# A change to a kernel

A Trainium2 kernel in raw Bass. Each change is traced through the code before it is run; then its result is given, and at the end why.

## The inputs

From the reference program:

~~~python
D_MODEL = 1024
BATCH = 1
SEQ = 1024
DEPTH = 1
CHUNK = 64
D_MIX = D_MODEL
D_MLSTM = D_MIX // 2
D_POOL = D_MIX - D_MLSTM
N_MLSTM_HEADS = 4
HEAD_DIM = D_MLSTM // N_MLSTM_HEADS
POOL_WINDOWS = (2, 4, 8, 16)
N_POOL_GROUPS = len(POOL_WINDOWS)
POOL_GROUP_DIM = D_POOL // N_POOL_GROUPS
CONV_WIDTH = 4
D_FF = 4 * D_MODEL
OFF_Q = 0
OFF_K = OFF_Q + D_MLSTM
OFF_V = OFF_K + D_MLSTM
OFF_G = OFF_V + D_MLSTM
OFF_O = OFF_G + 2 * N_MLSTM_HEADS
OFF_P = OFF_O + D_MLSTM
D_IN = OFF_P + D_POOL
ALPHA = (2.0 * DEPTH) ** 0.25
BETA = (8.0 * DEPTH) ** -0.25
LN_EPS = 1e-5
_first_inputs = first_inputs
_narrow_inputs = first_inputs
N_META = 16
Q_BLOCK = 128
D_CONV = 512
CONV_WIDTH_2 = 31
N_HEADS = 8
QK_NOPE = 64
QK_ROPE = 32
V_HEAD = 64
D_ATTN = N_HEADS * V_HEAD
Q_LORA = 384
KV_LORA = 256
ROPE_THETA = 10000.0
D_MIX_2 = D_CONV + D_ATTN
D_IN_2 = 2 * D_CONV + Q_LORA + KV_LORA + QK_ROPE
D_FF_2 = 2816
FFN_CONV_WIDTH = 3
EPS = 1e-6
NEG = -1e30
D_MIX_3 = 2 * D_MODEL
def setup_inputs(seed=0):
    out = dict(first_inputs(seed))
    for name, value in second_inputs(seed + 1).items():
        if name != "x":
            out[name + "_2"] = value
    for name, value in third_inputs(seed + 2).items():
        if name != "x":
            out[name + "_3"] = value
    return out
def setup_inputs(seed=0):
    import zlib
    import numpy as np
    out = dict(_drawn_inputs(seed))
    spreads = {}
    factors = {}
    for name, (base, spread) in spreads.items():
        noise = np.random.default_rng([zlib.crc32(name.encode()), seed]).standard_normal(out[name].shape)
        drawn = base * np.exp(spread * noise) if base else spread * noise
        out[name] = __import__('jax').numpy.asarray(drawn.astype(out[name].dtype))
    for name, factor in factors.items():
        out[name] = (out[name] * factor).astype(out[name].dtype)
    return out
~~~

## The kernel

This version passes the check below. Parts that the changes do not touch are left out, as marked.

~~~python
from contextlib import ExitStack
import numpy as np
import concourse.bass as bass
from concourse import mybir
P = 128
S = 1024
D = 1024
DC = D // P
META = 16
WIDE = 1044
F32, F32R = mybir.dt.float32, mybir.dt.float32r
ACT, ALU, AX = mybir.ActivationFunctionType, mybir.AluOpType, mybir.AxisListType
ALPHA = 2.0 ** 0.25
LN_EPS, EPS = 1e-5, 1e-6
BLOCKS = 8
TWO = [(0, 512), (512, 512)]
THREE = [(0, 348), (348, 348), (696, 348)]
FFN2 = [(14, 342), (356, 342), (698, 342)]
H1, FF1 = 4, 32
OFF_G, OFF_O, OFF_P = 1536, 1544, 2056
CONV1 = 4
H2, QK, NOPE, ROPE = 8, 96, 64, 32
CONV2, FF2, CONV3 = 31, 22, 3
# ... lines 24 to 30 stand in the diff
N_TILES = -(-N_BLOCKS // BLOCKS)
VECTORS = [
    ("w_conv", CONV1 * 8), ("hn_g", 4), ("pool_scale", 4), ("ln1_g", 8), ("ln1_b", 8), ("ln2_g", 8), ("ln2_b", 8),
    ("mix_norm_g_2", 8), ("q_norm_g_2", 3), ("kv_norm_g_2", 2), ("conv_w_2", CONV2 * 4), ("conv_b_2", 4),
    ("conv_ln_g_2", 4), ("conv_ln_b_2", 4), ("conv_out_g_2", 4), ("attn_out_g_2", 4), ("ffn_norm_g_2", 8),
    ("ffn_conv_w_2", CONV3 * 44), ("ffn_conv_b_2", 44), ("final_norm_g_2", 8), ("pre_norm_g_3", 8), ("b_a2_3", 4),
    ("a_ln_g_3", 8), ("a_ln_b_3", 8), ("b_norm_g_3", 8), ("post_norm_g_3", 8),
]
VCOL = {}
for _name, _n in VECTORS:
    VCOL[_name] = sum(n for _, n in VECTORS[:len(VCOL)])
N_VEC = sum(n for _, n in VECTORS)
class Stream:
    def __init__(self, sem, name, base=0):
        self.sem, self.name, self.base, self.count = sem, name, base, 0
class Product:
    def __init__(self, key, first, width, cols, slot, freed):
        self.key, self.first, self.width, self.cols = key, first, width, cols
        self.slot, self.freed, self.done, self.tiles = slot, (slot, freed), None, 0
class Lane:
    def __init__(self, e, own):
        self.e, self.own, self.tail, self.seen = e, own, None, {}
    def wait_ge(self, stream, value):
        if self.seen.get(stream.name, 0) < value:
            self.seen[stream.name] = value
            self.e.wait_ge(stream.sem, stream.base + value)
    def settle(self):
        if self.tail is not None:
            self.wait_ge(*self.tail)
    def mark(self, ins, inc):
        if isinstance(inc, Product):
            ins.then_inc(inc.slot.sem, 1)
            self.tail = inc.freed
            return
        stream = inc or self.own
        ins.then_inc(stream.sem, 1)
        stream.count += 1
        self.tail = (stream, stream.count)
    def tt(self, out, a, b, op, inc=None):
        self.mark(self.e.tensor_tensor(out, a, b, op), inc)
    def ts(self, out, a, s1, s2, op0, op1, inc=None):
        if s2 is None:
            self.mark(self.e.tensor_scalar(out, a, s1, None, op0), inc)
        else:
            self.mark(self.e.tensor_scalar(out, a, s1, s2, op0, op1), inc)
    def stt(self, out, a, s, b, op0, op1, inc=None):
        self.mark(self.e.scalar_tensor_tensor(out, a, s, b, op0, op1), inc)
    def scan(self, out, a, b, first, op0, op1, inc=None):
        self.mark(self.e.tensor_tensor_scan(out, a, b, first, op0, op1), inc)
    def reduce(self, out, a, op, inc=None, negate=False):
        self.mark(self.e.tensor_reduce(out, a, AX.X, op, negate=negate), inc)
    def reciprocal(self, out, a, inc=None):
        self.mark(self.e.reciprocal(out, a), inc)
    def dcopy(self, out, a, inc=None):
        self.mark(self.e.tensor_copy(out, a), inc)
    def memset(self, out, value, inc=None):
        self.mark(self.e.memset(out, value), inc)
    def act(self, out, a, func, bias=0.0, scale=1.0, accum=None, inc=None):
        if accum is None:
            self.mark(self.e.activation(out, a, func, bias=bias, scale=scale), inc)
        else:
            self.mark(self.e.activation(out, a, func, bias=bias, scale=scale, accum_out=accum), inc)
    def copy(self, out, a, inc=None):
        self.mark(self.e.copy(out, a), inc)
    def mm(self, products, inc, transpose=False):
        for out, lhsT, rhs, start, stop in products:
            if transpose:
                ins = self.e.transpose(out, lhsT, rhs)
            else:
                ins = self.e.matmul(out, lhsT, rhs, start=start, stop=stop, skip_group_check=True)
        self.mark(ins, inc)
    def dma(self, out, in_, inc):
        self.e.dma_start(out, in_).then_inc(inc.sem, 16)
        inc.count += 16
def advance(steps, n):
    for _ in range(n):
        if next(steps, None) is None:
            return
def drain(steps):
    for _ in steps:
# ... lines 111 to 117 left out
class Core:
    def __init__(self, nc, ctx, dram):
# ... lines 120 to 130 left out
        self.products, self.finished, self.at = {}, [], {}
        self.cast_next, self.load_next = 0, 0
        self.x_plain = self.same_place("x_plain", [P, 2, DC, WIDE])
# ... lines 134 to 162 left out
    def real(self, m):
        return self.res[:, m, META:META + S]
    def claim(self, key, width, cols, parts=1):
        before = []
# ... lines 167 to 175 left out
        self.products[key] = p
# ... lines 177 to 179 left out
    def product(self, t, key, chunks, hi, lo, pieces, ready, parts=1):
        p, before = self.claim(key, len(pieces), pieces[0][1], parts)
# ... lines 182 to 185 left out
        for i, (t0, m) in enumerate(pieces):
            for k in range(len(chunks)):
# ... lines 188 to 205 left out
                if last and last_k:
                    p.tiles = self.tiles_done
                    p.done = (self.pe_products, self.pe_products.count)
# ... lines 209 to 211 left out
        before = []
# ... lines 213 to 219 left out
        self.products[key] = p
# ... lines 221 to 227 left out
    def close(self, t, ins, p, used):
# ... lines 229 to 233 left out
        if p:
            p.tiles, p.done = self.tiles_done, (self.pe_products, self.pe_products.count)
# ... lines 236 to 317 left out
class HalfNorm:
# ... lines 319 to 346 left out
    def dve_root(self, v, u, root, tmp, eps):
        v.wait_ge(self.guess, u + 1)
        self.k.root_newton(v, root, tmp, self.k.ps[:, 6 + u % 2, :], D, eps)
    def dve_scale(self, v, u, k, x, gain, root):
        v.stt(x, x, self.k.column(gain, k), root, ALU.mult, ALU.mult, inc=self.scaled)
class Mixer1:
# ... lines 353 to 498 left out
    def act_products(self, a, name):
        k = self.k
        for p in k.since(self.act_at, name):
# ... lines 502 to 505 left out
            a.wait_ge(*p.done)
# ... lines 507 to 560 left out
    def act(self, a):
# ... lines 562 to 581 left out
        a.wait_ge(*k.products["pool", 3].done)
# ... lines 583 to 642 left out
                self.dve_pools(v, ("weigh", n))
                pr = self.prob[:, (n % 2) * 512:(n % 2) * 512 + w]
                v.wait_ge(self.exped, n + 1)
                if t0 == j * P:
                    v.tt(pr[:, 0:P], pr[:, 0:P], k.upper[:, :], ALU.mult)
                    v.settle()
                v.wait_ge(self.score, n + 1)
                v.tt(pr, pr, ps[:, 4 + i % 2, 0:w], ALU.mult, inc=self.weighted)
                n += 1
            sl = slice(half * 512, (half + 1) * 512)
            v.wait_ge(self.spread_out, 4 * h + 4)
            v.wait_ge(self.size_den, 2 * h + half + 1)
            v.tt(self.floor[:, sl], self.hbuf[:, sl], self.floor[:, sl], ALU.max)
            v.settle()
            v.reciprocal(self.floor[:, sl], self.floor[:, sl])
            v.settle()
            v.tt(self.hbuf[:, sl], ps[:, 6, :], self.floor[:, sl], ALU.mult, inc=self.h_half)
        h_all = self.hbuf[:, 0:S]
        v.wait_ge(self.h_mean, h + 1)
        v.tt(h_all, h_all, self.floor[:, 0:S], ALU.subtract, inc=self.h_centred)
        self.dve_pools(v, ("mean", h))
        v.wait_ge(self.h_guess, h + 1)
        k.root_newton(v, halves_of(self.m_bc[:, 0:S]), halves_of(self.prob[:, 0:S]), ps[:, 6:8, :], P, LN_EPS)
        v.stt(h_all, h_all, k.column("hn_g", h), self.m_bc[:, 0:S], ALU.mult, ALU.mult)
        v.settle()
        v.wait_ge(*k.products["o", h].freed)
        v.tt(self.mix[:, h, 0:S], h_all, self.o_sig[h % 2][:, 0:S], ALU.mult, inc=self.mixed)
        self.dve_pools(v, ("root", h))
    def dve(self, v):
        k, ps, work = self.k, self.k.ps, self.work
        self.dve_at = [0]
        v.memset(k.tiny[:, 0:1], LN_EPS)
        v.memset(k.tiny[:, 1:2], EPS)
        v.memset(k.tiny[:, 2:3], 1.0)
        v.memset(k.ones[:, :], 1.0, inc=k.ones_set)
        for c in range(8):
            v.wait_ge(self.x_rounded, c + 1)
            v.tt(k.x_lo[:, c, 0:S], k.res[:, c, 0:S], k.x_hi[:, c, 0:S].bitcast(F32), ALU.subtract, inc=self.x_ready)
        gts = work[:, 5, 0:S]
        i_row, f_row, l_row, e_row = work[0:4, 5, 0:S], work[0:4, 6, 0:S], work[0:4, 0, 0:S], work[0:4, 1, 0:S]
        one_row, A = work[0:4, 2, 0:S], work[0:4, 3, 0:S]
        B, M, AM = self.row_b[0:4, 0:S], self.row_m[0:4, 0:S], self.row_am[0:4, 0:S]
        p = k.products["gates",]
        v.memset(one_row, 1.0)
        v.wait_ge(self.small, 48)
        v.wait_ge(*p.done)
        v.ts(halves_of(gts[0:36, :]), k.view(p, slice(0, 36)), self.gate_bias[0:36, :], None, ALU.add, None, inc=p)
        v.settle()
        v.dcopy(f_row, gts[32:36, :])
        v.settle()
        v.stt(e_row, f_row, -1.0, f_row, ALU.mult, ALU.max, inc=self.size_f)
        for x in (self.q_in, self.k_in):
            v.memset(x[:, 0:3], 0.0)
        v.wait_ge(self.softplus, 1)
        v.settle()
        v.stt(l_row, f_row, 0.0, e_row, ALU.min, ALU.subtract)
        v.settle()
        v.scan(A, one_row, l_row, 0.0, ALU.mult, ALU.add)
        v.settle()
        v.tt(B, i_row, A, ALU.subtract, inc=self.rows)
        v.settle()
        v.scan(M, one_row, B, 0.0, ALU.mult, ALU.max, inc=self.rows)
        v.settle()
        v.tt(AM, A, M, ALU.add, inc=self.rows)
        v.wait_ge(self.b_turned, 1)
        v.dcopy(self.b_cols[:, :, :], ps[:, 4, 0:32].rearrange("p (j h) -> p j h", h=H1), inc=self.b_ready)
        self.dve_prepare(v, 0)
        for h in range(H1):
            self.dve_attend(v, h)
            self.dve_pools(v, ("head", h + 1))
            if h + 1 < H1:
                self.dve_prepare(v, h + 1)
        v.settle()
        for i, c in enumerate(self.ORDER):
            v.wait_ge(self.m_rounded, i + 1)
            if c < 4:
                v.tt(k.x_lo[:, c, 0:S], self.mix[:, c, 0:S], k.x_hi[:, c, 0:S].bitcast(F32), ALU.subtract, inc=self.m_ready)
            else:
                g = c - 4
                v.stt(halves_of(k.x_lo[:, c, 0:S]), ps[:, 4 + 2 * (g % 2):6 + 2 * (g % 2), :], k.column("pool_scale", g),
# ... lines 723 to 729 stand in the diff
        self.kept = ExitStack()
        self.total2 = core.sbuf("squares_2", [P, WIDE], ctx=self.kept)
        with ExitStack() as ctx:
            with ExitStack() as inner:
                self.h_hi = core.sbuf("h1_hi", [P, 6, S], F32R, ctx=inner)
                self.h_lo = core.sbuf("h1_lo", [P, 6, S], F32R, ctx=inner)
                self.tmp = core.sbuf("h1_tmp", [P, 2, S], ctx=inner)
                self.total = core.sbuf("total_1", [P, S], ctx=inner)
            plain = core.sbuf("h1_plain", [P, 2, 6, S], ctx=ctx)
        halves = lambda part, slot: [plain[:, part, slot, 512 * i:512 * i + 512] for i in range(2)]
        self.mean, self.root, self.root_tmp, *self.squares = halves(1, 4) + halves(1, 5) + halves(0, 4)
        own = [h for part in range(2) for slot in (2, 3) for h in halves(part, slot)]
        self.mean2, self.root2, self.root_tmp2, self.squares2, self.part2 = own[0], own[1], own[2], own[3:6], own[6:8]
        self.x_again = [s(f"x_landed{i}") for i in range(4)]
        self.x1_rounded, self.x1_ready = s("x1_rounded"), s("x1_ready")
        self.h_squared, self.h_rounded, self.h_ready = s("hidden_squared"), s("hidden_rounded"), s("hidden_ready")
        self.events = [(j, 0) for j in range(4)] + [(j, 1) for j in range(4)] + [(j, None) for j in range(4, FF1)]
        self.event = {e: i for i, e in enumerate(self.events)}
        self.meta, self.edge_rounded, self.edge_ready = s("meta_landed"), s("edge_rounded"), s("edge_ready")
        self.edge_square, self.x2_rounded, self.x2_ready = s("edge_square"), s("x2_rounded"), s("x2_ready")
        self.x2_square, self.x2_total, self.h0_spilled = s("x2_square"), s("x2_total"), s("h0_spilled")
    def sp(self, d):
        k, dram = self.k, self.k.dram
        k.load(d, k.at["mixed"][0])
        d.wait_ge(self.mixer.m_ready, 8)
        for i in range(4):
            d.dma(k.res[:, 2 * i:2 * i + 2, META:META + S], dram["x"][2 * i:2 * i + 2].rearrange("k p t -> p k t"), self.x_again[i])
        k.load(d, k.at["norm 2"][0])
        d.wait_ge(*k.products["ff1", FF1 - 1, None].done)
        d.dma(k.res[:, :, 0:META], dram["meta"], self.meta)
        for i in range(2):
            k.load(d, k.at["apply 2", i][0])
            d.wait_ge(self.meta, 16)
            d.wait_ge(self.x2_ready, 8 * i + 8)
            c0, c1 = (0, META + 512) if i == 0 else (META + 512, WIDE)
            d.dma(dram["spill_2"][:, :, c0:c1], k.res[:, :, c0:c1], self.h0_spilled)
    def h_done(self, j):
        return self.event[(j, 1) if j < 4 else (j, None)] + 1
    def pe_out(self, t, i):
        m_ready = self.mixer.m_ready
        for m in range(8):
            yield from self.k.product(t, ("out1", i, m), [block_of("w_out", c, m * P) for c in self.ORDER],
                                      lambda c: self.k.x_hi[:, self.ORDER[c], :], lambda c: self.k.x_lo[:, self.ORDER[c], :],
                                      TWO[i:i + 1], lambda c, _: [(m_ready, c + 1)])
    def pe_hidden(self, t, j, half):
# ... lines 775 to 782 stand in the diff
                                      TWO if half is None else TWO[half:half + 1], lambda c, i: [(self.h_ready, self.h_done(ks[c]))])
    def pe_norm(self, t, u, squares, fill, n, name):
        i = u % 2
        self.norm.pe_sum(t, u, self.total[:, 512 * i:512 * i + 512])
        advance(fill, n[0])
        self.k.label(("sum " + name, i))
        advance(fill, n[1])
        self.k.label(("mean " + name, i))
        for c in range(8):
            advance(fill, n[1])
            self.k.label(("square " + name, i, c))
            self.norm.pe_square(t, u, c, squares[c % 3])
        for c in range(8):
            advance(fill, n[2])
            self.k.label(("apply " + name, i, c))
    def pe(self, t):
        k = self.k
        k.label("mixed")
        drain(self.pe_out(t, 0))
        k.label("out1")
        fill = self.pe_out(t, 1)
        self.pe_norm(t, 0, self.squares, fill, self.NORM1[0], "1")
        drain(fill)
        k.label(("apply 1", 0))
        def rows(half):
            for j in range(4):
                yield from self.pe_hidden(t, j, half)
        fill = rows(0)
        self.pe_norm(t, 1, self.squares, fill, self.NORM1[1], "1")
        drain(fill)
        k.label(("apply 1", 1))
        drain(rows(1))
        k.label(("group", 0))
        for g in range(FF1 // 4 - 1):
            for j in range(4 * g + (4 if g == 0 else 2), 4 * g + 6):
                drain(self.pe_hidden(t, j, None))
            drain(self.pe_project(t, g))
            k.label(("group", g + 1))
        for j in range(FF1 - 2, FF1):
            drain(self.pe_hidden(t, j, None))
        k.label("norm 2")
        drain(self.pe_project(t, 7, 0))
        k.label("project 7")
        fill = self.pe_project(t, 7, 1)
        for i in range(2):
            self.pe_norm(t, 2 + i, self.squares2, fill, self.NORM2, "2")
            drain(fill)
            k.label(("apply 2", i))
    def act_products(self, a, name):
        k = self.k
        for p in k.since(self.act_at, name):
            if p.key[0] != "ff1":
                k.cast(a, p.tiles)
                continue
            _, j, half = p.key
            e = self.event[j, half]
            r = self.tmp[:, j % 2, :] if half is None else self.tmp[:, j % 2, 512 * half:512 * half + 512]
            h = self.h_hi[:, j % 6, :] if half is None else self.h_hi[:, j % 6, 512 * half:512 * half + 512]
            k.cast(a, p.tiles)
            a.wait_ge(*p.done)
            a.wait_ge(self.h_ready, e - 1)
# ... lines 844 to 850 stand in the diff
        i, cols = u % 2, slice(512 * (u % 2), 512 * (u % 2) + 512)
        self.norm.act_mean(a, u, mean)
        self.act_products(a, ("sum " + name, i))
        self.act_products(a, ("mean " + name, i))
        for c in range(8):
            self.norm.act_square(a, u, c, self.k.real(c)[:, cols], squares)
            self.act_products(a, ("square " + name, i, c))
        self.norm.act_guess(a, u, root, eps)
        for c in range(8):
            a.wait_ge(self.norm.scaled, 8 * u + c + 1)
            apply(c, cols, self.k.real(c)[:, cols])
            self.act_products(a, ("apply " + name, i, c))
    def act(self, a):
        k = self.k
        self.act_at = [len(k.finished[:k.at["mixed"][1]])]
        def apply_1(c, cols, x):
            a.act(x, x, ACT.Identity, bias=k.column("ln1_b", c))
            a.settle()
            a.wait_ge(*k.products["out1", cols.start // 512, 7].done)
            a.copy(k.x_hi[:, c, cols], x, inc=self.x1_rounded)
        self.act_products(a, "out1")
        for i in range(2):
            self.act_norm(a, i, self.squares, self.mean, self.root, "1", LN_EPS, apply_1)
            self.act_products(a, ("apply 1", i))
        for g in range(FF1 // 4):
            self.act_products(a, ("group", g))
        self.act_products(a, "norm 2")
        a.wait_ge(self.meta, 16)
        a.wait_ge(*k.products["ff1", FF1 - 1, None].done)
        for c in range(8):
            a.act(k.x_hi[:, c, 0:META], k.res[:, c, 0:META], ACT.Copy, scale=k.column("mix_norm_g_2", c), inc=self.edge_rounded)
        a.act(self.part2[0][:, 0:8 * META].rearrange("p (k t) -> p k t", k=8), k.res[:, :, 0:META], ACT.Square, inc=self.edge_square)
        self.act_products(a, "project 7")
        def apply_2(c, cols, x):
            a.act(x, x, ACT.Identity, bias=k.column("ln2_b", c))
            a.settle()
            a.act(k.x_hi[:, c, META + cols.start:META + cols.stop], x, ACT.Copy, scale=k.column("mix_norm_g_2", c), inc=self.x2_rounded)
            n = 8 * (cols.start // 512) + c
            if c == 0:
                a.wait_ge(self.edge_ready, 9)
                a.act(self.total2[:, META + cols.start:META + cols.stop], x, ACT.Square, inc=self.x2_square)
            else:
                a.wait_ge(self.x2_total, 7 * (n // 8) + max(c - 2, 0))
                a.act(self.part2[c % 2], x, ACT.Square, inc=self.x2_square)
        for i in range(2):
            self.act_norm(a, 2 + i, self.squares2, self.mean2, self.root2, "2", LN_EPS, apply_2)
            self.act_products(a, ("apply 2", i))
    def dve_products(self, v, name):
        k = self.k
        for p in k.since(self.dve_at, name):
            if p.key[0] == "out1":
                _, i, m = p.key
                cols = slice(512 * i, 512 * i + 512)
                x = k.real(m)[:, cols]
                v.wait_ge(*p.done)
                v.wait_ge(self.x_again[m // 2], 32)
                v.stt(x, x, ALPHA, k.ps[:, p.first, 0:512], ALU.mult, ALU.add, inc=p)
                self.dve_total(v, i, m)
            elif p.key[0] == "ff1":
                _, j, half = p.key
                e = self.event[j, half]
                cols = slice(0, S) if half is None else slice(512 * half, 512 * half + 512)
                r = self.tmp[:, j % 2, cols]
                v.wait_ge(*p.freed)
                v.tt(r, r, r, ALU.mult, inc=self.h_squared)
                v.wait_ge(self.h_rounded, e + 1)
                v.tt(self.h_lo[:, j % 6, cols], r, self.h_hi[:, j % 6, cols].bitcast(F32), ALU.subtract, inc=self.h_ready)
            else:
                _, g, m, half = p.key
                v.wait_ge(*p.done)
                v.settle()
                if half is None:
                    x = k.real(m)
                    v.stt(halves_of(x), halves_of(x), ALPHA if g == 0 else 1.0, k.view(p), ALU.mult, ALU.add, inc=p)
                else:
                    x = k.real(m)[:, 512 * half:512 * half + 512]
                    v.stt(x, x, 1.0, k.ps[:, p.first, 0:512], ALU.mult, ALU.add, inc=p)
                    self.dve_total(v, half, m)
    def dve_total(self, v, i, m):
        if m:
            cols = slice(512 * i, 512 * i + 512)
            v.settle()
            v.tt(self.total[:, cols], self.k.real(0)[:, cols] if m == 1 else self.total[:, cols], self.k.real(m)[:, cols], ALU.add,
                 inc=self.norm.total if m == 7 else None)
    def dve_norm(self, v, u, mean, root, tmp, name, gain, eps, split):
        i, cols = u % 2, slice(512 * (u % 2), 512 * (u % 2) + 512)
        x = lambda c: self.k.real(c)[:, cols]
        v.settle()
        self.dve_products(v, ("sum " + name, i))
        self.dve_products(v, ("mean " + name, i))
        for c in range(8):
            self.norm.dve_centre(v, u, c, x(c), mean)
            self.dve_products(v, ("square " + name, i, c))
        v.settle()
        self.norm.dve_root(v, u, root, tmp, eps)
        self.norm.dve_scale(v, u, 0, x(0), gain, root)
        for c in range(8):
            if c < 7:
                self.norm.dve_scale(v, u, c + 1, x(c + 1), gain, root)
            split(c, cols, x(c))
            self.dve_products(v, ("apply " + name, i, c))
    def dve(self, v):
        k = self.k
        self.dve_at = [k.at["mixed"][1]]
        def split_1(c, cols, x):
            v.wait_ge(self.x1_rounded, 8 * (cols.start // 512) + c + 1)
            v.tt(k.x_lo[:, c, cols], x, k.x_hi[:, c, cols].bitcast(F32), ALU.subtract, inc=self.x1_ready)
        self.dve_products(v, "out1")
        for i in range(2):
            self.dve_norm(v, i, self.mean, self.root, self.root_tmp, "1", "ln1_g", LN_EPS, split_1)
            self.dve_products(v, ("apply 1", i))
        for g in range(FF1 // 4):
            self.dve_products(v, ("group", g))
        self.dve_products(v, "norm 2")
        v.wait_ge(*k.products["ff1", FF1 - 1, None].done)
        v.settle()
        v.memset(k.res[:, :, META + S:WIDE], 0.0)
        for x in (k.x_hi, k.x_lo):
            v.memset(x[:, :, META + S:WIDE].bitcast(F32), 0.0)
        v.memset(self.total2[:, META + S:WIDE], 0.0)
        for c in range(8):
            v.wait_ge(self.edge_rounded, c + 1)
            v.stt(k.x_lo[:, c, 0:META], k.res[:, c, 0:META], k.column("mix_norm_g_2", c), k.x_hi[:, c, 0:META].bitcast(F32),
                  ALU.mult, ALU.subtract, inc=self.edge_ready)
        v.wait_ge(self.edge_square, 1)
        v.reduce(self.total2[:, 0:META], self.part2[0][:, 0:8 * META].rearrange("p (k t) -> p t k", k=8), ALU.add, inc=self.edge_ready)
        self.dve_products(v, "project 7")
        def split_2(c, cols, x):
            n = 8 * (cols.start // 512) + c
            real = slice(META + cols.start, META + cols.stop)
            v.wait_ge(self.x2_rounded, n + 1)
            v.stt(k.x_lo[:, c, real], x, k.column("mix_norm_g_2", c), k.x_hi[:, c, real].bitcast(F32), ALU.mult, ALU.subtract, inc=self.x2_ready)
            if c:
                v.wait_ge(self.x2_square, n + 1)
                v.settle()
                v.tt(self.total2[:, real], self.total2[:, real], self.part2[c % 2], ALU.add, inc=self.x2_total)
        for i in range(2):
            self.dve_norm(v, 2 + i, self.mean2, self.root2, self.root_tmp2, "2", "ln2_g", LN_EPS, split_2)
# ... lines 989 to 991 left out
class Mixer2:
# ... lines 993 to 995 left out
    def __init__(self, core, ffn):
# ... lines 997 to 1012 left out
        self.keys = [core.x_plain[:, 0, 5 + i, :] for i in range(3)]
        self.q_t = [core.x_plain[:, 1, 5 + i, :] for i in range(2)]
# ... lines 1015 to 1018 left out
        self.part, self.p_rounded, self.p_ready = s("latent_normed"), s("latent_rounded"), s("latent_ready")
# ... lines 1020 to 1139 left out
    def act_u_row(self, a, c):
        a.wait_ge(*self.k.products["q2", 7, 2].done)
        a.wait_ge(*self.k.products["keys", 3, 2].done)
# ... lines 1143 to 1149 left out
        p, before = k.claim(key, 3, 348)
# ... lines 1151 to 1168 left out
    def pe_values(self, t):
        k = self.k
        yield from k.moving_product(t, "v2", [("w_ukv_2", c * P, P, [(0, 2 * j * P + 64, 64), (64, (2 * j + 1) * P + 64, 64)])
                                              for c in range(2) for j in range(4)],
                                    [k.x_hi[:, 3 + c, :] for c in range(2)], [k.x_lo[:, 3 + c, :] for c in range(2)],
                                    [0] + [META + n * P for n in range(8)], lambda c: (self.p_ready, c + 1))
# ... lines 1175 to 1188 left out
    def first_key(self, i):
        return META + (i - 1) * P if i else 0
    def scores(self, n):
        i = ITEMS2[n][1]
        b, nk = self.BANK[i], META + i * P
        return self.k.ps[:, b:b + -(-nk // 512), :].rearrange("p a b -> p (a b)")[:, 0:nk]
    def pe_score(self, t, n):
        h, i = ITEMS2[n]
        q0, nk = self.first_key(i), META + i * P
# ... lines 1198 to 1211 left out
    def pe_turn(self, t, n):
# ... lines 1213 to 1215 left out
        for first in range(0, i + 1, 4):
            r, bank = self.pe_turn_bank(t)
            products = []
            for b in range(first, min(first + 4, i + 1)):
                rows, cols = (META, slice(0, META)) if b == 0 else (P, slice(META + (b - 1) * P, META + b * P))
# ... lines 1221 to 1223 left out
    def pe_weigh(self, t, n):
# ... lines 1225 to 1235 left out
        products = []
        for b in range(i + 1):
            c = P if b == i and i else 0
            keys = slice(0, META if b == 0 else P)
# ... lines 1240 to 1319 left out
    def act_products(self, a, name):
        k = self.k
        for p in k.since(self.act_at, name):
            kind, n, i = p.key if len(p.key) == 3 else (*p.key, None)
            k.cast(a, p.tiles)
            a.wait_ge(*p.done)
            cols = None if i is None else slice(THREE[i][0], THREE[i][0] + THREE[i][1])
            bank = k.ps[:, p.first, :]
            if kind == "v2":
                rows = slice(0, P if n else META)
# ... lines 1330 to 1339 left out
    def act_exp(self, a, n):
        x, nk = n % 18, META + ITEMS2[n][1] * P
# ... lines 1342 to 1346 left out
    def act_turned(self, a, n):
# ... lines 1348 to 1350 left out
        for r, first, m in self.turn_ring[n]:
            a.wait_ge(self.filled, r + 1)
            a.wait_ge(self.weighed, self.free_for(n))
            rows = slice(0, META if i == 0 else P)
            a.copy(pt[rows, first:first + m, side], self.k.ps[rows, 4 + r % 2, 0:m * P].rearrange("p (n q) -> p n q", q=P), inc=self.copied)
    def free_for(self, n):
        i, buffers = ITEMS2[n][1], [(0,) if ITEMS2[m][1] == 0 else ((ITEMS2[m][1] - 1) // 2 % 2,) + (1,) for m, _ in self.groups]
        own = (0,) if i == 0 else ((i - 1) // 2 % 2,) + (1,)
        first = next(u for u, (m, items) in enumerate(self.groups) if n in items)
        return max([u + 1 for u in range(first) if buffers[u] == own], default=0)
    def act_spread(self, a, n):
        u, (m, items) = next((u, g) for u, g in enumerate(self.groups) if g[0] == n)
# ... lines 1363 to 1366 left out
    def act_o_row(self, a, c):
# ... lines 1368 to 1373 left out
        a.wait_ge(*k.products["keys", 3, 2].done)
        a.act(k.x_hi[:, 4 + c, :], self.M[4 + c], ACT.Copy, scale=k.column("attn_out_g_2", c), inc=self.m_rounded)
    def act(self, a):
# ... lines 1377 to 1384 left out
        a.wait_ge(self.part, 2)
# ... lines 1386 to 1389 left out
        a.wait_ge(*k.products["a", 3].done)
        for n, i in enumerate((3, 4, 0, 1, 2)):
            a.wait_ge(self.part, n + 1)
# ... lines 1393 to 1424 left out
    def act_out_row(self, a, m):
        k = self.k
        a.wait_ge(*k.products["uo" if m < 4 else "oo", 7].done)
# ... lines 1428 to 1433 left out
    def dve_gate(self, v, c, branch):
        k = self.k
        p = k.products["gate", c]
        v.wait_ge(*p.done)
# ... lines 1438 to 1447 left out
        v.wait_ge(*p.done)
        v.tt(thirds_of(self.u_pad[:, c, CONV2 - 1:]), k.view(p), thirds_of(self.sig), ALU.mult, inc=p)
    def dve_row(self, v, i, n):
# ... lines 1451 to 1453 left out
        v.wait_ge(*p.done)
# ... lines 1455 to 1460 left out
    def dve_normed(self, v, key, rows, nth, name):
        self.dve_root(v, key, self.T[11], self.sig, nth, len(rows) * P)
        for n, i in enumerate(rows):
            v.stt(self.T[i], self.T[i], self.k.column(name, n), self.T[11], ALU.mult, ALU.mult, inc=self.part)
    def dve_rotate_keys(self, v):
# ... lines 1466 to 1468 left out
        v.wait_ge(*p.done)
# ... lines 1470 to 1476 left out
    def dve_products(self, v, name):
        k = self.k
        for p in k.since(self.dve_at, name):
            if p.key[0] == "q2":
# ... lines 1481 to 1483 left out
                v.wait_ge(*p.done)
# ... lines 1485 to 1489 left out
    def dve_heads(self, v):
# ... lines 1491 to 1494 left out
        for q in self.q_t:
            v.memset(q[96:97, :], 0.0, inc=self.heads_set)
            v.settle()
            v.memset(q[96:97, META:META + S].rearrange("p (m l) -> p m l", l=P)[:, :, 0:64], -1e30, inc=self.heads_set)
        v.settle()
        v.memset(self.mix[:, 4:8, META + S:WIDE], 0.0)
# ... lines 1501 to 1508 left out
    def dve_head_out(self, v, n):
        u, (m, items) = next((u, g) for u, g in enumerate(self.groups) if g[0] == n)
        h, i = ITEMS2[items[0]]
        rows, w = slice(64 * (h % 2), 64 * (h % 2) + 64), 2 * P if i else META
# ... lines 1513 to 1529 left out
    def dve(self, v):
# ... lines 1531 to 1573 left out
        for m in range(8):
            p, x = k.products["uo", m], k.res[:, m, :]
            v.wait_ge(*p.done)
# ... lines 1577 to 1579 left out
        for m in range(8):
            p, x = k.products["oo", m], k.res[:, m, :]
            v.wait_ge(*p.done)
# ... lines 1583 to 1594 left out
class Ffn2:
    RING = 5
    def __init__(self, core, mixer):
# ... lines 1598 to 1606 left out
        self.h_rounded, self.h_ready = s("hidden2_rounded"), s("hidden2_ready")
        self.square, self.total = s("x3_square"), s("x3_total")
        self.x3_rounded, self.x3_ready, self.moments = s("x3_rounded"), s("x3_ready"), s("x3_moments")
        self.groups, done = [], 0
        for ks in [list(range(0, 2))] + [list(range(g, g + 4)) for g in range(2, FF2, 4)]:
            ahead = min(ks[-1] + 2, FF2)
            self.groups.append((list(range(done, ahead)), ks))
            done = ahead
        self.group_of = {k: g for g, (_, ks) in enumerate(self.groups) for k in ks}
    def sp(self, d):
        self.k.load(d, self.k.at["ffn 2"][0])
    def pe(self, t):
        k = self.k
        for g, (js, ks) in enumerate(self.groups):
# ... lines 1621 to 1624 left out
            for m in range(8):
                drain(k.product(t, ("down", g, m), [block_of("w_ffn_down_2", c, m * P) for c in ks],
                                lambda c: self.h_hi[:, ks[c] % self.RING, :], lambda c: self.h_lo[:, ks[c] % self.RING, :], TWO,
                                lambda c, _: [(self.h_ready, ks[c] + 1)]))
# ... lines 1629 to 1632 left out
    def act(self, a):
# ... lines 1634 to 1637 left out
        for g, (js, ks) in enumerate(self.groups):
            last = g == len(self.groups) - 1
            for j in js:
# ... lines 1641 to 1645 left out
                if j >= self.RING:
                    a.wait_ge(*k.products["down", self.group_of[j - self.RING], 7].done)
                a.copy(self.h_hi[:, j % self.RING, :], self.conv[:, 0, :], inc=self.h_rounded)
            for m in range(8):
                k.cast(a, k.products["down", g, m].tiles)
                if last:
                    x = k.real(m)
                    a.wait_ge(self.h_ready, FF2)
# ... lines 1654 to 1657 left out
                    a.wait_ge(*k.products["up", FF2 - 1, 1].done)
                    a.act(k.x_hi[:, m, 0:S], x, ACT.Copy, scale=self.gains[:, m:m + 1], inc=self.x3_rounded)
    def dve(self, v):
# ... lines 1661 to 1667 left out
        for g, (js, ks) in enumerate(self.groups):
            last = g == len(self.groups) - 1
            for j in js:
                for i in range(2):
# ... lines 1672 to 1674 left out
                    v.wait_ge(*p.done)
                    v.settle()
                    v.tt(thirds_of(up), k.view(p), thirds_of(self.rms[:, META - 2:META + S]), ALU.mult, inc=p)
# ... lines 1678 to 1687 left out
                v.tt(self.h_lo[:, j % self.RING, :], self.conv[:, 0, :], self.h_hi[:, j % self.RING, :].bitcast(F32), ALU.subtract, inc=self.h_ready)
            for m in range(8):
                p, x = k.products["down", g, m], k.real(m)
                v.wait_ge(*p.done)
# ... lines 1692 to 1702 left out
class Mixer3:
    FILL_V, FILL_NORM, FILL_SGU, FILL_FIRST, FILL_STEP, FILL_ROOT = 4, 2, 4, 3, 2, 10
    SCALE, TAU = P ** -0.5, 1.0 / 16.0
    def __init__(self, core, ffn, norm):
        self.k, self.ffn, self.norm = core, ffn, norm
        earlier = iter(Mixer1.TOTALS.items())
        s = lambda name: core.s_after(name, *next(earlier)) if len(core.totals) < len(Mixer1.TOTALS) else core.s(name)
# ... lines 1710 to 1719 left out
        self.rms, self.tmp, self.rms2 = W[0], W[1], W[2]
# ... lines 1721 to 1742 left out
    def sp(self, d):
# ... lines 1744 to 1747 left out
        d.dma(dram["spill_3"][:, :, 0:S], k.res[:, :, META:META + S], self.spilled)
# ... lines 1749 to 1833 left out
    def pe_gla(self, t):
        k, ps = self.k, self.k.ps
        drain(self.pe_next_head(t, 0))
        k.label(("next", 0))
        for h in range(H3):
# ... lines 1839 to 1888 left out
            k.label(("next", h + 1))
# ... lines 1890 to 1933 left out
    def act_gla(self, a):
        k, ps = self.k, self.k.ps
        self.act_products(a, ("next", 0))
        for h in range(H3):
# ... lines 1938 to 1968 left out
            self.act_products(a, ("next", h + 1))
        self.act_operand(a, (6, 7))
    def act_operand(self, a, rows):
        k = self.k
        a.wait_ge(*k.products["bg", 7].done)
# ... lines 1974 to 1976 left out
    def act(self, a):
# ... lines 1978 to 1983 left out
        k.root_guess(a, self.rms2, self.tmp, D, EPS, self.guess)
        self.act_sgu(a)
        self.act_gla(a)
    def dve_products(self, v, name):
        k = self.k
        for p in k.since(self.dve_at, name):
            n, i = p.key[0], p.key[-1]
            v.wait_ge(self.spilled, 16)
            v.wait_ge(*p.done)
# ... lines 1993 to 2020 left out
    def dve_sgu(self, v):
# ... lines 2022 to 2034 left out
        for u in (4, 5):
            cols = slice(512 * (u - 4), 512 * (u - 3))
            v.settle()
            self.norm.dve_root(v, u, self.root[:, cols], self.tmp[:, cols], EPS)
# ... lines 2039 to 2073 left out
    def dve_gla(self, v):
# ... lines 2075 to 2081 left out
        self.dve_products(v, ("next", 0))
        for h in range(H3):
# ... lines 2084 to 2128 left out
            self.dve_products(v, ("next", h + 1))
# ... lines 2130 to 2135 left out
    def dve(self, v):
# ... lines 2137 to 2140 left out
        k.root_newton(v, halves_of(self.rms), halves_of(self.tmp), ps[:, 4:6, :], D, EPS)
        v.tt(self.tmp, self.rms, self.rms, ALU.mult)
        v.settle()
        v.tt(halves_of(self.tmp), ps[:, 6:8, :], halves_of(self.tmp), ALU.mult, inc=self.scale_ready)
# ... lines 2145 to 2148 left out
        k.root_newton(v, self.rms2, self.W[3], self.tmp, D, EPS)
# ... lines 2150 to 2152 left out
class Out3:
# ... lines 2154 to 2168 left out
    def sp(self, d):
# ... lines 2170 to 2178 left out
        for j in range(2):
            for half in range(2):
                c = slice(4 * half, 4 * half + 4)
                d.dma(k.x_plain[:, j, c, 0:512], dram["spill_3"][:, c, 512 * j:512 * j + 512], self.x3_back[2 * j + half])
# ... lines 2183 to 2217 left out
    def act_products(self, a, name):
        k = self.k
        for p in k.since(self.act_at, name):
# ... lines 2221 to 2224 left out
            a.wait_ge(*p.done)
# ... lines 2226 to 2260 left out
    def dve_post(self, v, i):
# ... lines 2262 to 2266 left out
        for c in range(8):
# ... lines 2268 to 2271 left out
            v.tt(x, x, k.x_plain[:, i, c, 0:512], ALU.add, inc=self.finished)
# ... lines 2273 to 2288 left out
        core = Core(nc, ctx, dram)
# ... lines 2290 to 2344 left out
def kernel(**inputs):
# ... lines 2346 to 2352 left out
    arrays = {
# ... lines 2354 to 2357 left out
        "meta": inputs["meta_tokens_2"].T.reshape(DC, P, META).transpose(1, 0, 2),
# ... lines 2359 to 2374 left out
~~~

## The check

Each version is built for the chip and then run in the instruction-level simulator with its race detector on. The run must end, and the outputs must be finite and agree with the reference within bounds. A version can fail by a data race, a semaphore race, a deadlock, NaN or inf, wrong values, a read of memory that it has not written, or a refusal by the build. The simulator fills memory that was never written with NaN and refuses most reads of bytes that still belong to an earlier tile.

## Change 1, to the kernel above

~~~diff
--- before.py
+++ after.py
@@ -24,7 +24,7 @@
 H3, CHUNK = 4, 64
 OFF3 = dict(u=0, v=1024, gate=2048, q=3072, k=3584, bv=4096, bgate=5120, lr=6144)
 N_BLOCKS = (
-    8 * (1 + 4 * 4 + 4) + 2 * 8 * 8 + 2 * 8 * 32 + 2 * 8 * 4
+    8 * (1 + 4 * 4 + 4) + 2 * 8 * 8 + 2 * 8 * 32 + 2 * 8 * 5
     + 8 * 14 + 4 * 2 * 2 + 8 * 3 + 8 * 8 + 3 * 8 * 22
     + 8 * (8 * 3 + 1 + 4 * 6) + 2 * 16 * 8
 )
@@ -723,7 +723,7 @@
                       halves_of(k.x_hi[:, c, 0:S].bitcast(F32)), ALU.mult, ALU.subtract, inc=self.m_ready)
 class Ffn1:
     NORM1 = ((3, 2, 3), (3, 2, 1))
-    NORM2 = (2, 1, 1)
+    NORM2 = (3, 2, 2)
     ORDER = Mixer1.ORDER
     def __init__(self, core, mixer, norm):
         self.k, self.mixer, self.norm, s = core, mixer, norm, core.s
@@ -775,8 +775,10 @@
         pieces = TWO if half is None else TWO[half:half + 1]
         yield from self.k.product(t, ("ff1", j, half), [block_of("w_ff1", c, j * P) for c in range(8)], self.k.hi, self.k.lo, pieces,
                                   lambda c, i: [(self.x1_ready, 8 * (i if half is None else half) + c + 1)])
+    def rows_of(self, g):
+        return range(4 * g, 4 * g + 4) if g < 6 else range(24, 26) if g == 6 else range(26, 32)
     def pe_project(self, t, g, half=None):
-        ks = range(4 * g, 4 * g + 4)
+        ks = self.rows_of(g)
         for m in range(8):
             yield from self.k.product(t, ("ff2", g, m, half), [block_of("w_ff2", c, m * P) for c in ks],
                                       lambda c: self.h_hi[:, ks[c] % 6, :], lambda c: self.h_lo[:, ks[c] % 6, :],
@@ -844,7 +846,8 @@
             a.act(halves_of(r) if half is None else r, k.view(p) if half is None else k.ps[:, p.first, 0:512], ACT.Relu, inc=p)
             a.wait_ge(self.h_squared, e + 1)
             if j >= 6:
-                a.wait_ge(*k.products["ff2", (j - 6) // 4, 7, None].done)
+                group = next(g for g in range(8) if j - 6 in self.rows_of(g))
+                a.wait_ge(*k.products["ff2", group, 7, None].done)
             a.copy(h, r, inc=self.h_rounded)
         k.cast(a, k.at[name][0])
     def act_norm(self, a, u, squares, mean, root, name, eps, apply):
~~~

### Trace

1. Hunks in order.
 - `N_BLOCKS`: one term goes from `2 * 8 * 4` to `2 * 8 * 5`, which alters the weight block and tile totals.
 - `NORM2`: (2,1,1) becomes (3,2,2), so more fill steps of `pe_project(t, 7, 1)` go between norm steps.
 - `rows_of`: groups 0..5 keep four rows, group 6 has 24,25, group 7 has 26..31. `pe_project` takes `ks` from it, so ring slots `ks[c] % 6` change for groups 6 and 7.
 - ACT: the `j >= 6` wait picks the group that holds row j-6.

2. Does the block total match? ff1 and ff2 once each give 2\*8\*32. The extra passes are ff1 rows 0..3 twice (4\*8 = 32) and project 7 twice (8\*6 = 48). That makes 80 = `2 * 8 * 5`; formerly 32 + 32 = 64. Group 6 uses 16 blocks, and each half of project 7 uses 48, six tiles. The total agrees.

3. Are rows produced before they are read? At g=0 the PE computes hidden 4,5 and projects 0..3. At g=3 it computes 14..17 and projects 12..15. At g=6 it computes 26..29 and projects 24,25. Then 30,31 are computed, and project 7 reads 26..31. `h_done(ks[c])` gives the event of each row, and `range` indexing works for all lengths. Every row from 0 to 31 is used once per column.

4. Is a ring slot overwritten too early by a hidden row? j=6 waits for group 0, j=16 (row 10) for group 2, j=29 (row 23) for group 5, and j=30,31 (rows 24,25, slots 0,1) for group 6. The PE issues project 6 before hidden 30, so that wait can be met. `a.wait_ge(*k.products["ff2", group, 7, None].done)` closes ring reuse. Groups 0..6 all have key `None`, and group 7 is never looked up there, since j-6 is at most 25.

5. Does `NORM2` starve anything? During u=2 the calls ask for 3 + 2 + 8\*2 + 8\*2 = 37 steps of the fill, then `drain(fill)` finishes it before `("apply 2", 0)`. `advance` returns on an exhausted generator, so u=3 is harmless. SP loads up to `k.at["apply 2", 0][0]` before it waits on `x2_ready`. The bodies of `product` and `cast` are partly left out; the printed lines show no cycle.

6. Which slots does project 7 now occupy? 26..31 mod 6 = 2,3,4,5,0,1, all six, where the old rows 28..31 used 4,5,0,1 only. Who else uses slots 2 and 3? `h1_hi` and `h1_lo` are allocated in `inner`, and `plain` ("h1_plain", [P, 2, 6, S]) follows once `inner` is closed. Its 12\*S floats have the size of the two rings together, so part 0 appears to lie over `h1_hi` and part 1 over `h1_lo`. The allocator is not printed, but the scratch names and slot indices have no other reading.

7. `own = [h for part in range(2) for slot in (2, 3) ...]` gives:
 - own[0], own[1] = hi slot 2, first and second half (`mean2`, `root2`);
 - own[2], own[3] = hi slot 3 (`root_tmp2`, `squares2[0]`);
 - own[4], own[5] = lo slot 2 (`squares2[1]`, `squares2[2]`);
 - own[6], own[7] = lo slot 3 (`part2[0]`, `part2[1]`).

 Row 26 sits in slot 2 and row 27 in slot 3, so all the norm 2 scratch now lies over live operands.

8. First collision: after `act_products(a, "norm 2")`, ACT waits on `self.meta` and on `k.products["ff1", FF1 - 1, None].done`. It then writes `self.part2[0][:, 0:8 * META]` with Square, which is lo slot 3, columns 0..127. Project 7 half 0 comes after ff1 31 on the PE and reads `self.h_lo[:, 27 % 6, :]` at columns 0..511 for m=0..7. Does a wait hold the Square behind those reads? ff1 31 done precedes them, the meta DMA is gated by the same product, and `edge_square` is an increment only. Nothing orders the write after the reads. The Trainium skill's architecture overview says engines run in parallel and order only through semaphores.

9. Second collision: in norm u=2, `act_square` gets `squares2`, with c=0 into `squares2[0]` (hi slot 3, columns 512..1023) and c=2 into `squares2[2]` (lo slot 2, second half). The fill, project 7 half 1, reads exactly columns 512..1023 of rows 26 and 27. By the square steps only some of its 48 steps are issued, and all later m need these rows again. So even a lucky order replaces h with squares. `root2` in hi slot 2, second half, adds another case. `mean2` lies in columns 0..511, which half 0 has finished by then.

10. Forecast: counts, ring waits and labels hold. The six-row last group removes the spare slots 2 and 3 on which norm 2 scratch rests. ACT's write to `part2[0]` against the PE's reads of row 27 is unordered on every schedule and is met first. Wrong sums would follow behind it. A data race is the expected first report.

Verdict before the run: it fails with a data race (chance of passing: 3 in 100).

### Result

The version failed with a data race.

~~~text
RaceCondition: Single-core race (core 0)
WRITE(h1_plain) without proper synchronization with prior op READ(h1_lo) which is PE instruction #4459, but this WRITE is only synchronized with PE instructions through #4418.
Prior Instruction I-5232 :  PE Matmult out=[dt.float32@psum_set+1024:[[4096, 128], [1, 512]]] in=[dt.float32r@h1_lo_set+3072:[[6144, 128], [1, 512]], dt.float32r@w_hi1_set+640:[[1024, 128], [1, 128]]] start_tensor_calc=False stop_tensor_calc=False tile_size=(128, 128) tile_position=(0, 0) 
Current Instruction I-18626 : ACT Activation out=[dt.float32@h1_plain_set+9216:[[12288, 128], [1, 128]]] in=[dt.float32@res_set:[[8352, 128], [1044, 8], [1, 16]], 0, 1, 0] func=ActivationFunctionType.Square  update:S[edge_square]++1
~~~

## Trying a fix

Step 8 found this: the Square's write at h1_plain+9216 is h1_lo+3072, slot 3, which PE #4459 reads for row 27; ACT is ordered only through #4418. Steps 7 and 9 show the wider overlap. A repair must move the early square and leave columns 512..1023 to the fill.

~~~diff
--- before.py
+++ after.py
@@ -739,5 +739,5 @@
         halves = lambda part, slot: [plain[:, part, slot, 512 * i:512 * i + 512] for i in range(2)]
         self.mean, self.root, self.root_tmp, *self.squares = halves(1, 4) + halves(1, 5) + halves(0, 4)
-        own = [h for part in range(2) for slot in (2, 3) for h in halves(part, slot)]
+        own = [halves(part, slot)[0] for part in range(2) for slot in range(4)]
         self.mean2, self.root2, self.root_tmp2, self.squares2, self.part2 = own[0], own[1], own[2], own[3:6], own[6:8]
         self.x_again = [s(f"x_landed{i}") for i in range(4)]
@@ -883,5 +883,5 @@
         for c in range(8):
             a.act(k.x_hi[:, c, 0:META], k.res[:, c, 0:META], ACT.Copy, scale=k.column("mix_norm_g_2", c), inc=self.edge_rounded)
-        a.act(self.part2[0][:, 0:8 * META].rearrange("p (k t) -> p k t", k=8), k.res[:, :, 0:META], ACT.Square, inc=self.edge_square)
+        a.act(self.tmp[:, 0, 0:8 * META].rearrange("p (k t) -> p k t", k=8), k.res[:, :, 0:META], ACT.Square, inc=self.edge_square)
         self.act_products(a, "project 7")
         def apply_2(c, cols, x):
@@ -977,5 +977,5 @@
                   ALU.mult, ALU.subtract, inc=self.edge_ready)
         v.wait_ge(self.edge_square, 1)
-        v.reduce(self.total2[:, 0:META], self.part2[0][:, 0:8 * META].rearrange("p (k t) -> p t k", k=8), ALU.add, inc=self.edge_ready)
+        v.reduce(self.total2[:, 0:META], self.tmp[:, 0, 0:8 * META].rearrange("p (k t) -> p t k", k=8), ALU.add, inc=self.edge_ready)
         self.dve_products(v, "project 7")
         def split_2(c, cols, x):
~~~

All eight scratch pieces take columns 0..511, free once project 7 half 0 is summed. The edge square uses `tmp` row 0, whose last reader, row 30, precedes the row 31 `h_squared` that ACT already awaited. No count changes. The risk is Mixer2's left-out reuse of this memory, since `part2[1]` and `part2[0]` move to other places, and any unseen effect of the longer fill. Neither looks likely, so a pass is expected. Chance of passing: 82 in 100.

The patched version failed with a data race.

~~~text
RaceCondition: Single-core race (core 0)
WRITE(u_padded) without proper synchronization with prior op READ(h1_plain) which is DVE instruction #603, but this WRITE is only synchronized with DVE instructions through #602.
Prior Instruction I-22111 : DVE TensorTensor wait:S[x2_ready]>=16 out=[dt.float32@squares_2_set+528:[[1044, 128], [1, 512]]] in=[dt.float32@squares_2_set+528:[[1044, 128], [1, 512]], dt.float32@h1_plain_set+9216:[[12288, 128], [1, 512]]] op=AluOpType.add  update:S[x2_total]++1
Current Instruction I-22112 : DVE Memset out=[dt.float32@u_padded_set:[[4296, 128], [1074, 4], [1, 30]]] mode=Const constant=0  update:S[dve_steps]++1
~~~

### A second try, on top of the first

The first fault is gone; the relocation exposed another. The first try put `part2[1]` at h1_plain+9216, where `part2[0]` had been. For c=7 the last addition, DVE #603, reads it. That addition waited for `x2_ready` 16, so DVE is known finished only through #602, and no printed line settles after #603. The next instruction, the memset of `u_padded`, writes those bytes. With the old placement the c=6 addition read h1_plain+9216, and the settle for c=7 covered it, while c=7 read 9728. The skill's VectorE page says that program order alone does not make same-engine reuse safe. A repair must settle after the last addition. Likely the left-out Mixer2 writers on other engines are gated by `x2_ready`, so the addition should also precede that increment.

~~~diff
--- before.py
+++ after.py
@@ -983,9 +983,10 @@
             real = slice(META + cols.start, META + cols.stop)
             v.wait_ge(self.x2_rounded, n + 1)
-            v.stt(k.x_lo[:, c, real], x, k.column("mix_norm_g_2", c), k.x_hi[:, c, real].bitcast(F32), ALU.mult, ALU.subtract, inc=self.x2_ready)
             if c:
                 v.wait_ge(self.x2_square, n + 1)
                 v.settle()
                 v.tt(self.total2[:, real], self.total2[:, real], self.part2[c % 2], ALU.add, inc=self.x2_total)
+            v.stt(k.x_lo[:, c, real], x, k.column("mix_norm_g_2", c), k.x_hi[:, c, real].bitcast(F32), ALU.mult, ALU.subtract, inc=self.x2_ready)
+            v.settle()
         for i in range(2):
             self.dve_norm(v, 2 + i, self.mean2, self.root2, self.root_tmp2, "2", "ln2_g", LN_EPS, split_2)
~~~

The addition now comes before the `x2_ready` increment, and the closing settle waits for that increment, so both DVE reads are complete before the memset. ACT's square waits only for earlier `x2_total` counts, so the new order makes no cycle, and all counts stay. What remains is a left-out writer or wait in Mixer2 that meets the moved scratch in another way. The reordering covers every writer gated by `x2_ready`, so a pass is likely. Chance of passing: 86 in 100.

The patched version passed the check.

The pass confirms that the four parts suffice together; a chip was not tried. Moving the edge square cures the first fault, clearing columns 512..1023 removes the collisions of step 9, which no run reported, and the closing settle gives the order that the second message misses. Only the settle after the last addition bears on that message; the patch settles after every `c`. Putting the addition before the `x2_ready` increment rests on left-out Mixer2 lines and was not tested alone. It adds order that neither message asks for: from c=1 on, the `x_lo` subtraction now waits for ACT's square. "program order alone does not make same-engine reuse safe" overstates the page, which speaks of read-after-write; this was a write after a read.

## Why change 1 failed

The rule, from the message and the architecture page: engines order only through semaphores, and a wait on the last producer does not cover the readers issued after it. Before the change, slots 2 and 3 were last read by project 6, which the PE issues before ff1 31, so ACT's wait for ff1 31 was enough. A chip could be harmed too: if ACT's write lands before the last of project 7 half 0's reads of row 27, those matmuls take squares for the lo part of h (not run).

The second fault came from the first try's placement, not from the change. Its rule, from the second message: the check also wants VectorE's own earlier read covered by a wait or an explicit drain before VectorE overwrites the bytes. No run showed that a chip would be harmed by this one.

The trace in hindsight. Steps 6 to 8 decided it: slots of rows 26..31, the map of `own`, and ACT's waits. Recounted: 80 extra blocks, 37 fill steps for u=2, 128 columns.

Step 6 inferred the overlay of `h1_plain` on the rings with the allocator left out; the message confirms it for the lo part. Step 7's "all the norm 2 scratch now lies over live operands" is too wide: the four pieces in columns 0..511 lie over operands that are live only until project 7 half 0 has read them, and of the printed writes to these pieces only the edge square comes before that. Step 9's "only some of its 48 steps are issued" rests on the left-out yields of `product`; its collisions were not reached by the first run. The patched version does not have them: the norm 2 scratch still lies over ring slots, now 0 to 3, but only in columns 0..511, while the fill reads columns 512..1023.

The first try's forecast named the Mixer2 reuse of moved `part2` memory as a risk and called it unlikely; that is where the second run failed.

To carry over. When a regrouping makes the last group read more ring slots, list those slots and compare them with any scratch overlaid on the ring, then check that the first writer of each piece waits for the last group's reads of those bytes and not merely for the last producer. When scratch is moved, check its last reader against the next owner of the new bytes too.
